# A change to a kernel

A Trainium2 kernel in raw Bass. Each change is traced through the code before it is run; then its result is given, and at the end why.

## The inputs

From the reference program:

~~~python
D_MODEL = 1024
BATCH = 1
SEQ = 256
DEPTH = 2
N_A_LAYERS = DEPTH // 2
N_B_LAYERS = DEPTH - N_A_LAYERS
A_HEADS = 8
A_DK = 128
A_DV = 128
A_KEY_W = A_HEADS * A_DK
A_VAL_W = A_HEADS * A_DV
A_CONV_CH = 2 * A_KEY_W + A_VAL_W
A_IN_W = A_CONV_CH + A_VAL_W + 2 * A_HEADS
CONV_W = 4
CHUNK = 64
B_HEADS = 8
B_DH = 128
B_W = B_HEADS * B_DH
MOBA_BLOCK = 256
MOBA_TOPK = 3
Q_SUB = 32
N_BUCKETS = 32
MAX_DIST = 2048
EPS = 1e-6
N_MIXERS = 2
RET_HEADS = 4
RET_QK_DIM = D_MODEL // RET_HEADS
RET_V_DIM = 2 * D_MODEL // RET_HEADS
RET_QK_WIDTH = RET_HEADS * RET_QK_DIM
RET_WIDTH = RET_HEADS * RET_V_DIM
ROPE_BASE = 10000.0
ATT_HEADS = 16
ATT_HEAD_DIM = 2 * D_MODEL // ATT_HEADS
ATT_WIDTH = ATT_HEADS * ATT_HEAD_DIM
LEFT_CHUNKS = 8
BAND = (LEFT_CHUNKS + 1) * CHUNK
MAX_REL = 2 * CHUNK
N_RET_LAYERS = (DEPTH + 1) // 2
N_ATT_LAYERS = DEPTH // 2
_drawn_inputs = setup_inputs
def setup_inputs(seed=0):
    out = dict(first_inputs(seed))
    for name, value in second_inputs(seed + 1).items():
        if name != "x":
            out[name + "_2"] = value
    return out
def setup_inputs(seed=0):
    import zlib
    import numpy as np
    out = dict(_drawn_inputs(seed))
    spreads = {}
    factors = {'a_norm_g': 4.999,
     'a_out_norm_g': 8.0,
     'kv_norm_g': 8.0,
     'b_norm_g': 8.0,
     'rel_bias': 2.736,
     'final_norm_g': 4.723,
     'att_q_g_2': 7.877,
     'att_k_g_2': 7.725}
    for name, (base, spread) in spreads.items():
        noise = np.random.default_rng([zlib.crc32(name.encode()), seed]).standard_normal(out[name].shape)
        drawn = base * np.exp(spread * noise) if base else spread * noise
        out[name] = jnp.asarray(drawn.astype(out[name].dtype))
    for name, factor in factors.items():
        out[name] = (out[name] * factor).astype(out[name].dtype)
    return out
~~~

## The kernel

This version passes the check below. Parts that the changes do not touch are left out, as marked.

~~~python
import numpy as np
import concourse.bass as bass
from concourse import mybir
from contextlib import ExitStack
P = 128
S = 256
D = 1024
KT = D // P
HEADS = 8
DH = 128
EPS = 1e-6
F32 = mybir.dt.float32
# ... lines 13 to 19 left out
COLS = {}
_at = 0
for _name, _n in (("a_norm", 8), ("kv_norm", 8), ("b_norm", 8), ("final_norm", 8), ("norm2", 16), ("ret_gn", 16),
                  ("att_q", 1), ("att_k", 1), ("a_out", 1), ("conv", 96), ("cond", 8), ("ada_b", 48), ("rows", 2),
                  ("inv_freq", 1)):
    COLS[_name] = _at
    _at += _n
N_COLS = _at
C_IDENT, C_CAUSAL, C_STRICT, C_ONEHOT, N_CONST = 0, 128, 256, 384, 640
LEVELS = 7
N_CHUNKS = 112
RAW = 3
UNITS = 4
ADA_PAIRS = 24
JOB_OUT_A, JOB_B, JOB_OUT_B, JOB_C, JOB_OUT_C, JOB_D, JOB_OUT_D, N_JOBS = 16, 20, 36, 40, 64, 68, 100, 104
def chunks_of(job):
    if job < JOB_OUT_C:
        return [job]
    if job < JOB_D:
        return [JOB_OUT_C + 2 * (job - JOB_OUT_C) + h for h in range(2)]
    if job < JOB_OUT_D:
        return [job + 4]
# ... lines 42 to 47 stand in the diff
    if JOB_B <= c < JOB_OUT_B:
        return c + (0, 1, -1, 0)[(c - JOB_B) % 4]
    return c
def two_blocks(nc, x_in, wts, ada_w, cols_in, const_in, lmask_in, w_ab, rel_b, rel_d, dtab, pos, out,
               scr_b, scr_d):
    ctx = ExitStack()
    with ctx:
        def sb(name, shape, dt=F32):
            return ctx.enter_context(nc.sbuf_tensor(name, shape, dt))
        def sem(name):
            return ctx.enter_context(nc.semaphore(name))
        raw = sb("raw", [P, RAW, KT, 256])
        whi = sb("whi", [P, UNITS, 4, 256], F32R)
        wlo = sb("wlo", [P, UNITS, 4, 256], F32R)
# ... lines 62 to 69 left out
        ring = sb("ada_ring", [P, 2, KT, 128])
        cols = sb("columns", [P, N_COLS])
        cst = sb("cst", [P, N_CONST])
        ones = sb("ones", [P, P])
# ... lines 74 to 77 left out
        mod = sb("mod", [P, 48])
        gsc = sb("gsc", [P, 16])
        gfin = sb("gfin", [P, 8])
# ... lines 81 to 85 left out
        def col(name, k=0):
            return cols[:, COLS[name] + k:COLS[name] + k + 1]
        def A(at, *shape, parts=P):
            n = int(np.prod(shape))
            v = ar[0:parts, at:at + n]
            if len(shape) == 2:
                v = v.rearrange("p (a b) -> p a b", a=shape[0])
            if len(shape) == 3:
                v = v.rearrange("p (a b c) -> p a b c", a=shape[0], b=shape[1])
            return v
# ... lines 96 to 100 left out
        qh, kh, zt = A(0, 8, S), A(2048, 8, S), A(4096, 8, S)
        vr = A(6144, 16, P)
        kdec, qe = A(8192, 8, P), A(9216, 8, P)
        qkd = A(10240, 16, P)
        nt = A(12288, 16, P)
        tt = A(14336, 16, P)
        uu = A(16384, 16, P)
        xsq_a, rs_a = A(14336, 8, S), A(16384, S)
        tt32, uu32, xs32 = E(1024, 16, 32), E(1536, 16, 32), E(2048, 512)
        xs = E(2048, 4, 256)
        ee = [E(3072, 4, P), E(3584, 4, P)]
        ksq = [E(4096, 2, S), E(4608, 2, S)]
        vsil = [E(5120, 2, S), E(5632, 2, S)]
        eg = [E(4096, 2, P), E(4352, 2, P)]
        hf_a = E(6144, 8, S)
        qsq = E(6144, 8, S)
        vn0, vn1, st = A(12288, 8, P), A(13312, 8, P), A(14336, 8, P)
        osq, ors, oof = A(15360, 4, S), A(3072, 4, S), A(8192, 2, S)
# ... lines 119 to 124 stand in the diff
        ecol = sb("ecol", [P, 8])
        gq = sb("gq", [P, KT])[:, :]
        bias_at = 0
        hf, xsq = A(6144, 8, S), A(8192, 8, S)
        qraw, kraw = A(10240, 2, S), A(10752, 2, S)
        qn, kn = A(11264, 2, S), A(11776, 2, S)
        sqb, rsb = A(12288, 4, S), A(13312, 4, S)
        sqh, sql = ohi[:, 12:16, :], olo[:, 12:16, :]
        zs = A(14336, 4, S)
        vs = A(15360, 2, 512)
        ts = A(16384, 2, 384)
        pt = A(17152, 2, 384)
        of = A(8192, 2, S)
        sm = A(17920, 4, 4)
        cost, sint = A(3072, S), A(3328, S)
        dmat = A(3584, 4, 384)
        rt1, rt2 = A(16384, 2, S), A(16896, 2, S)
        sd = A(17408, 384)
        turns = sb("turns", [P, 4, S])
        ang, posi, tr1, tr2 = turns[:, 0, :], turns[:, 1, :].bitcast(I32), turns[:, 2, :], turns[:, 3, :]
        sq4 = A(2048, 4, S)
        zs_c = A(6144, 8, S)
# ... lines 147 to 149 left out
        ps = [ctx.enter_context(nc.psum_tensor(f"ps{i}", [P, 512], F32)) for i in range(8)]
# ... lines 151 to 155 left out
        for lv in range(1, LEVELS):
# ... lines 157 to 160 left out
            if lv >= 5:
                turn_order.append(f"mod{lv - 5}")
        turn_order += [f"sum{i}" for i in range(4)]
        def slot_of_level(lv, g):
            return turn_order.index(f"level{lv}_{g}")
        def slot_of_values(i):
            return turn_order.index(f"values{i}")
        def slot_of_mod(i):
            return turn_order.index(f"mod{i}")
        def slot_of_sum(i):
            return turn_order.index(f"sum{i}")
# ... lines 172 to 181 left out
        def group_banks(g):
            return (ps[0], ps[1], ps[7], ps[2]) if g % 2 else (ps[3], ps[4], ps[5], ps[6])
        x_in_sem = sem("x_in")
        cols_in_sem = sem("cols_in")
        const_in_sem = sem("const_in")
        ab_in_sem = sem("ab_in")
        rel_in_sem = sem("rel_in")
        rel_d_in_sem = sem("rel_d_in")
        lmask_in_sem = sem("lmask_in")
        pos_in_sem = sem("pos_in")
        dtab_in_sem = sem("dtab_in")
        ones_ok_sem = sem("ones_ok")
        w_units_sem = sem("w_units")
        hi_ok_sem = sem("hi_ok")
# ... lines 196 to 201 stand in the diff
        m1_add_sem = sem("m1_add")
        ss_ok_sem = sem("ss_ok")
        ss_read_sem = sem("ss_read")
        rs_ok_sem = sem("rs_ok")
        hf_ok_sem = sem("hf_ok")
        hh_ok_sem = sem("hh_ok")
        xg_hi_sem = sem("xg_hi")
        xg_lo_sem = sem("xg_lo")
        z0_scaled_sem = sem("z0_scaled")
        h_ok_sem = sem("h_ok")
        dve_own_sem = sem("dve_own")
        ab_ok_sem = sem("ab_ok")
        rows_ok_sem = sem("rows_ok")
        rowsT_ok_sem = sem("rowsT_ok")
# ... lines 216 to 259 left out
        ada_used_sem = sem("ada_used")
        ada_mul_sem = sem("ada_mul")
        mod_ok_sem = sem("mod_ok")
# ... lines 263 to 294 left out
        def _(sp):
            sp.dma_start(x[:, 0:4, :], x_in[:, 0:4, :]).then_inc(x_in_sem, 16)
            sp.dma_start(x[:, 4:8, :], x_in[:, 4:8, :]).then_inc(x_in_sem, 16)
            sp.dma_start(cols[:, :], cols_in).then_inc(cols_in_sem, 16)
            for c in range(N_CHUNKS):
# ... lines 300 to 302 left out
                if c == 0:
                    sp.dma_start(cst[:, :], const_in).then_inc(const_in_sem, 16)
                    sp.dma_start(A(6144, 8, 16), w_ab).then_inc(ab_in_sem, 16)
                    sp.dma_start(mask_in, lmask_in).then_inc(lmask_in_sem, 16)
                    sp.dma_start(A(8192, 8, parts=32), rel_b).then_inc(rel_in_sem, 16)
                for n in range(ADA_PAIRS):
                    if c == (ADA_AT[n - 1] + 3 if n else 8):
                        sp.wait_ge(ada_mul_sem, n)
                        sp.dma_start(ring[:, :, :, :].rearrange("p u a b -> p u (a b)"), ada_w[2 * n:2 * n + 2].rearrange("u p f -> p u f")).then_inc(ada_in_sem, 16)
# ... lines 312 to 315 left out
            for n in range(4):
                J = JOB_OUT_D + n
# ... lines 318 to 321 left out
        def _(pool):
            pool.memset(ones[:, :], 1.0).then_inc(ones_ok_sem, 1)
# ... lines 324 to 351 left out
            pool.tensor_scalar(fd[:, 0:127], fd[:, 127:254], 0.0, fd[:, 127:128], ALU.mult, ALU.add).then_inc(fd_ok_sem, 1)
            pool.tensor_scalar(fd[:, 384:512], fd[:, 255:383], 0.0, fd[:, 383:384], ALU.mult, ALU.add).then_inc(fd_ok_sem, 1)
# ... lines 354 to 364 left out
            pool.tensor_scalar(tr1, ang, float(1.0 / (2 * np.pi)), 12582912.0, ALU.mult, ALU.add).then_inc(rope_in_sem, 1)
# ... lines 366 to 379 left out
            pool.tensor_scalar(ang, ang, float(np.pi / 2), None, ALU.add).then_inc(rope_in_sem, 1)
# ... lines 381 to 383 left out
            pool.tensor_tensor(tr2, tr2, ang, ALU.add).then_inc(rope_in_sem, 1)
# ... lines 385 to 388 left out
            bias_b = A(bias_at, 8, 384)
# ... lines 390 to 393 left out
            bias_d = A(bias_at, 16, 384)
# ... lines 395 to 401 left out
        def _(pe):
            own_ss = [0]
            def mm(o, l, r, start, stop, skip=True):
                return pe.matmul(o, l, r, start=start, stop=stop, skip_group_check=skip)
# ... lines 406 to 410 left out
            def job(J, form, hi, lo, ready=None, split=None, at={}, heads=2, ready_sem=h_ok_sem):
# ... lines 412 to 414 left out
                for n, c in enumerate(cs):
                    for half in range(2):
                        unit = 2 * c + half
                        pe.wait_ge(lo_ok_sem, unit + 1)
                        for kk in range(4):
# ... lines 420 to 427 left out
                            for t in range(2):
                                w = slice(t * P, t * P + P)
                                for a, (ws, hs) in enumerate(((whi, hi), (whi, lo), (wlo, hi))):
                                    first = n == 0 and k == 0 and t == 0 and a == 0
                                    last = n == len(cs) - 1 and k == KT - 1 and a == 2
                                    if form == "T":
                                        m = mm(bank[:, t, :], ws[:, unit % UNITS, kk, w], hs[:, kx, :], first, last)
                                    else:
                                        m = mm(bank[:, t, :], hs[:, kx, w], ws[:, unit % UNITS, kk, :], first, last)
                        m.then_inc(w_units_sem, 1)
            def sums(src, n, width, cnt_sem, cnt):
                pe.wait_ge(ss_read_sem, own_ss[0])
                for t in range(n):
                    if cnt_sem is not None:
                        pe.wait_ge(cnt_sem, cnt(t))
                    m = mm(ssb[:, 0:width], ones[:, :], src(t), t == 0, t == n - 1)
                m.then_inc(ss_ok_sem, 1)
                own_ss[0] += 1
            def ada(n, bank=ps[7]):
                pe.wait_ge(ada_mul_sem, n + 1)
# ... lines 448 to 455 stand in the diff
                        pe.wait_ge(mod_ok_sem, n - 2)
                        ada(n)
            def keep_warm(n):
                for _ in range(n):
                    mm(ps[5][:, 0:P], ones[:, :], ones[:, :], True, True)
            pe.wait_ge(ones_ok_sem, 6)
            keep_warm(16)
            sums(lambda t: xsq_a[:, 4 * (t // 2) + t % 2, :], 4, S, sq_ok_sem, lambda t: t // 2 + 1)
            keep_warm(8)
            pe.wait_ge(const_in_sem, 16)
            def key_sums(i):
                pe.wait_ge(ksq_ok_sem, i + 1)
                for hh in range(2):
                    for c in range(2):
                        n = 8 * c + 2 * i + hh
                        m = mm(ps[7][:, n:n + 1], ksq[i % 2][:, hh, c * P:c * P + P], ones[:, 0:1], True, True)
                m.then_inc(ss_col_sem, 1)
            for i in range(4):
                job(2 * i, "T", hhi, hlo, ready=0 if i == 0 else None)
                if i == 0:
                    pe.wait_ge(ab_in_sem, 16)
                    for k in range(KT):
                        m = mm(ps[3][0:16, 0:S], A(6144, 8, 16)[:, k, :], hf_a[:, k, :], k == 0, k == KT - 1)
                    m.then_inc(ab_ok_sem, 1)
                    pe.wait_ge(rel_in_sem, 16)
                    mm(ps[4][0:8, 0:S], A(8192, 8, parts=32), onehot, True, True).then_inc(bias_ps_sem, 1)
# ... lines 482 to 489 left out
            def parts(J, s0, s1):
                for s in range(s0, s1):
# ... lines 492 to 496 left out
                    for t in range(2):
                        for a, (ws, hs) in enumerate(((whi, hhi), (whi, hlo), (wlo, hhi))):
                            m = mm(v2(pj[J % 2])[:, t, :], ws[:, unit % UNITS, s % 4, t * P:t * P + P], hs[:, s, :],
# ... lines 500 to 502 left out
            def decay_rows(p):
# ... lines 504 to 506 left out
                for hh in range(2):
                    h = 2 * p + hh
                    m = mm(ps[2 + 3 * (p % 2)][:, hh * S:hh * S + S], ident[0:16, h:h + 1].to_broadcast([16, P]), r16[:, 0, :], hh == 0, False)
                m.then_inc(gb_ok_sem, 1)
            def masked(p):
                pe.wait_ge(eg_ok_sem, p + 1)
                mm(ps[2 + 3 * (p % 2)][:, :], ident_r[:, :], causal_r[:, :].unsqueeze(1).to_broadcast([P, 4, P]), False, True).then_inc(mask_acc_sem, 1)
            def products(p, q):
# ... lines 515 to 519 left out
                for c in range(2):
                    for hh in range(2):
                        o = slice((2 * c + hh) * P, (2 * c + hh) * P + P)
                        sc = slice(c * P, c * P + P)
                        m = mm(b[:, o], kh[:, 2 * p + hh, sc], (qh if q else kh)[:, 2 * p + hh, sc], c == 0 and hh == 0, True)
# ... lines 525 to 546 left out
            def first_products(lv, c0):
                left = left_of(lv) if lv < 5 else lambda v: v
                n = 16 if lv < 5 else 32
                for m16 in range(16):
                    o = slice(c0 + m16 * n, c0 + m16 * n + n)
                    for k, r in steps_of(lv):
                        m = mm(ps[2 + k][block_of(r), o], nt[block_of(k), m16, block_of(r)], left(tt32[block_of(k), m16, :]), m16 == 0, True)
                return m
            def second_products(lv, c0):
                n = 16 if lv < 5 else 32
                for m16 in range(16):
                    o, i = slice(c0 + m16 * n, c0 + m16 * n + n), slice(m16 * n, m16 * n + n)
                    for _, r in steps_of(lv):
                        m = mm(ps[2 + r][block_of(r), o], uu32[block_of(r), m16, :], xs32[block_of(r), i], m16 == 0, True)
# ... lines 561 to 569 left out
            for lv in range(1, LEVELS):
# ... lines 571 to 573 left out
                if last:
                    pe.wait_ge(tt_diag_sem, 1)
                    for g in range(4):
                        for m4 in range(4):
                            o = slice(m4 * 64, m4 * 64 + 64)
                            m = mm(ps[2 + g][64:P, o], nt[0:64, 4 * g + m4, 64:P], tt[0:64, 4 * g + m4, 0:64], m4 == 0, True)
# ... lines 580 to 604 left out
                if last:
                    for g in range(4):
# ... lines 607 to 610 left out
                        for m4 in range(4):
                            o = slice(m4 * 64, m4 * 64 + 64)
                            to = slice(256 + m4 * 64, 256 + m4 * 64 + 64)
                            m = mm(b[0:64, to], xs[64:P, g, o], uu[64:P, 4 * g + m4, 64:P], m4 == 0, True)
# ... lines 615 to 620 left out
            for p in range(4):
                pe.wait_ge(u_ok_sem, p + 1)
                for hh in range(2):
                    m = mm(ps[2 + p][:, hh * P:hh * P + P], uu[:, 4 * p + hh, :], vr[:, 4 * p + hh, :], hh == 0, True)
                m.then_inc(un_ok_sem, 1)
            for p in range(4):
                pe.wait_ge(vn_ok_sem, p + 1)
                for hh in range(2):
                    m = mm(ps[2 + p][:, S + hh * P:S + hh * P + P], kdec[:, 2 * p + hh, :], vn0[:, 2 * p + hh, :], hh == 0, True)
                m.then_inc(st_ok_sem, 1)
            for p in range(4):
                pe.wait_ge(stv_sem, p + 1)
                for hh in range(2):
                    m = mm(ps[2 + p][:, hh * P:hh * P + P], kh[:, 2 * p + hh, P:S], st[:, 2 * p + hh, :], hh == 0, True)
                m.then_inc(ks_ok_sem, 1)
            for p in range(4):
                pe.wait_ge(rhs_ok_sem, p + 1)
                for hh in range(2):
                    m = mm(ps[2 + p][:, S + hh * P:S + hh * P + P], uu[:, 4 * p + 2 + hh, :], vr[:, 4 * p + 2 + hh, :], hh == 0, True)
                m.then_inc(vn1_ok_sem, 1)
            def outputs(p):
                b = ps[2 + p]
                pe.wait_ge(vn1v_sem, p + 1)
                for hh in range(2):
                    h = 2 * p + hh
                    mm(b[:, hh * S:hh * S + P], vn0[:, h, :], qkd[:, 4 * p + hh, :], hh == 0, False)
                    mm(b[:, hh * S + P:hh * S + S], st[:, h, :], qe[:, h, :], False, False)
                    m = mm(b[:, hh * S + P:hh * S + S], vn1[:, h, :], qkd[:, 4 * p + 2 + hh, :], False, hh == 1)
                m.then_inc(o_ok_sem, 1)
            def output_sums(p):
                pe.wait_ge(osq_ok_sem, p + 1)
                mm(taken(slot_of_sum(p))[:, :], ones[:, :], osq[:, 2 * (p % 2):2 * (p % 2) + 2, :], True, True).then_inc(os_ok_sem, 1)
# ... lines 653 to 658 left out
            def out_tiles(J, k0, k1, split):
                for k in range(k0, k1):
# ... lines 661 to 667 left out
                    for t in range(2):
                        for a, (ws, hs) in enumerate(((whi, ohi), (whi, olo), (wlo, ohi))):
                            m = mm(v2(pj[J % 2])[:, t, :], ws[:, unit % UNITS, k % 4, t * P:t * P + P], hs[:, k, :],
                                   k == 0 and t == 0 and a == 0, k == KT - 1 and a == 2)
                return m
            for k in range(0, KT, 2):
                m = out_tiles(JOB_OUT_A, k, k + 2, 0)
                if k == 0:
                    output_sums(2)
                if k == 2:
                    m.then_inc(w_units_sem, 1)
                if k == 6:
                    m.then_inc(w_units_sem, 2)
                m = out_tiles(JOB_OUT_A + 1, k, k + 2, 0)
                if k == 0:
                    output_sums(3)
            m.then_inc(w_units_sem, 1)
            ada(ADA_EARLY - 1)
# ... lines 686 to 692 stand in the diff
                mm(ssb[:, :], ones_r[:, :], sqh[:, 2 * k:2 * k + 2, :], True, False)
                mm(ssb[:, :], ones_r[:, :], sql[:, 2 * k:2 * k + 2, :], False, True).then_inc(ss_ok_sem, 1)
                own_ss[0] += 1
            def scores(i, soft0, q_ready):
                q_ready()
                pe.wait_ge(t_soft_sem, 2 * (soft0 + i))
                for hh in range(2):
                    mm(ps[3 + hh][:, 0:256], qn[:, hh, P:S], kn[:, hh, :], True, False)
                    m = mm(ps[3 + hh][:, 256:384], qn[:, hh, 0:P], kn[:, hh, 0:P], False, True)
                    m.then_inc(s_ok_sem, 1)
            def attend(J0, pairs, soft0, o0, h_q, h_kv, normed, ready, extra):
                def turn(i):
                    pe.wait_ge(p_soft_sem, soft0 + i + 1)
                    if soft0 == 0:
                        pe.wait_ge(ss_read_sem, own_ss[0])
                    for hh in range(2):
                        if soft0 == 4 and hh and 1 <= i < 5:
                            pe.wait_ge(mod_ok_sem, 18 + i)
# ... lines 711 to 715 left out
                def mix(i):
                    pe.wait_ge(pT_v_sem, 2 * (soft0 + i) + 2)
                    Jv = J0 + 4 * i + 3
                    pe.wait_ge(bank_free[Jv % 2], Jv // 2 - 5)
                    pe.wait_ge(o_split_sem, o0 + i)
                    for hh in range(2):
                        mm(ps[6][:, hh * S:hh * S + S], vs[:, 0, hh * P:hh * P + P], pt[:, hh, 0:256], hh == 0, False)
                        m = mm(ps[6][:, hh * S + P:hh * S + S], vs[:, 1, hh * P:hh * P + P], pt[:, hh, 256:384], False, hh == 1)
# ... lines 724 to 727 left out
                for i in range(pairs):
                    J = J0 + 4 * i
# ... lines 730 to 750 left out
                    extra(J + 3)
                    if normed:
                        scores(i, soft0, lambda: pe.wait_ge(qk_ok_sem, 2 * i + 2))
                    else:
                        scores(i, soft0, lambda: banks_copied(J))
                return lambda: turn(pairs - 1), lambda: mix(pairs - 1)
            turn_last, mix_last = attend(JOB_B, 4, 0, 4, (hhi, hlo), (ohi[:, 8:16, :], olo[:, 8:16, :]), False, 8, ada_after)
            out_tiles(JOB_OUT_B, 0, 4, 4).then_inc(w_units_sem, 1)
            out_tiles(JOB_OUT_B, 4, 6, 4)
            turn_last()
            out_tiles(JOB_OUT_B + 1, 0, 2, 4)
            mix_last()
            out_tiles(JOB_OUT_B + 1, 2, 6, 4)
            out_tiles(JOB_OUT_B, 6, 8, 4).then_inc(w_units_sem, 2)
# ... lines 765 to 770 stand in the diff
                for Jv in (JOB_C + 6 * h + 4, JOB_C + 6 * h + 5):
                    pe.wait_ge(bank_free[Jv % 2], Jv // 2 - 5)
                pe.wait_ge(sd_ok_sem, h + 1)
                pe.wait_ge(o_split_sem, 8 + 2 * h)
                for t in range(4):
                    b = ps[3 + t // 2]
                    c0 = (t % 2) * S
                    mm(b[:, c0:c0 + S], vs[:, 0, t * P:t * P + P], sd[:, 0:256], t % 2 == 0, False)
                    m = mm(b[:, c0 + P:c0 + S], vs[:, 1, t * P:t * P + P], sd[:, 256:384], False, t % 2 == 1)
                m.then_inc(o_ok_sem, 1)
            def sums_c(h):
                if h < 3:
                    sums(lambda t: sq4[:, t, :], 2, S, o_add_sem, lambda t: h + 1)
                else:
                    sums(lambda t: sq4[:, t, :], 4, S, o_sq_sem, lambda t: h + 1)
            for h in range(4):
# ... lines 787 to 797 left out
                else:
                    sums(lambda t: xsq[:, 6 + t, :], 2, S, m1_add_sem, lambda t: 2)
                pe.wait_ge(rope_ok_sem, 2 * h + 2)
                pe.wait_ge(sd_ok_sem, h)
                for kt in range(2):
                    mm(ps[5][:, 0:256], kn[:, kt, 0:P], qn[:, kt, :], kt == 0, False)
                    m = mm(ps[5][:, 256:384], kn[:, kt, P:S], qn[:, kt, P:S], False, kt == 1)
                m.then_inc(sc_ok_sem, 1)
                job(J + 3, "T", hhi, hlo)
                ada_after(J + 3)
                job(J + 4, "S", hhi, hlo)
                ada_after(J + 4)
                job(J + 5, "S", hhi, hlo)
                ada_after(J + 5)
            mix_c(3)
            for J in range(JOB_OUT_C, JOB_D):
                if J == JOB_OUT_C:
                    job(J, "T", ohi, olo, split=8, at={4: lambda: sums_c(3)})
# ... lines 816 to 821 stand in the diff
            for J in range(JOB_OUT_D, N_JOBS):
                if J == JOB_OUT_D:
                    job(J, "T", ohi, olo, split=16, at={8: turn_last, 12: mix_last})
                else:
                    job(J, "T", ohi, olo)
        @block.scalar
        def _(act):
            ss_n = [0]
            def ln_exp_set():
                act.add_instruction(mybir.InstLoadActFuncSet(name=nc.get_next_instruction_name(), act_func_set_id=6, ins=[], outs=[]))
            def high(c, halves=range(2)):
                if c >= N_CHUNKS:
                    return
                for half in halves:
# ... lines 836 to 861 left out
            def square_x(J0, gain=None):
                for n in range(4):
                    J = J0 + n
                    if J0 == JOB_OUT_C:
                        for c in chunks_of(J)[0 if n else 1:]:
                            high(c + 1)
                    elif n != 1:
                        high(max(J, J0 + 1) + 1)
                    if n == 3:
                        high(chunks_of(J0 + 4)[0] + 1, range(1))
                    bank_taken(act, J)
                    if J0 == JOB_OUT_A:
                        for t in (2 * n, 2 * n + 1):
                            act.activation(hhi[:, t, :], x[:, t, :], ACT.Copy, scale=col("b_norm", t)).then_inc(xg_hi_sem, 1)
                    if gain is None:
                        act.activation(xsq[:, 2 * n:2 * n + 2, :], x[:, 2 * n:2 * n + 2, :], ACT.Square).then_inc(sq_ok_sem, 1)
                    else:
                        for t in (2 * n, 2 * n + 1):
                            m = act.activation(xsq[:, t, :], x[:, t, :], ACT.Square, scale=gain(t))
                        m.then_inc(sq_ok_sem, 1)
# ... lines 882 to 889 left out
            act.activation(gq, cols[:, COLS["final_norm"]:COLS["final_norm"] + KT], ACT.Square).then_inc(gq_ok_sem, 1)
            act.wait_ge(cols_in_sem, 16)
            act.activation(sil[:, :], cols[:, COLS["cond"]:COLS["cond"] + KT], ACT.Silu).then_inc(sil_ok_sem, 1)
# ... lines 893 to 911 left out
            for J in range(8):
# ... lines 913 to 918 left out
                if J == 1:
# ... lines 920 to 923 left out
                    act.activation(rcol[:, :], cols[0:16, COLS["rows"] + 1:COLS["rows"] + 2], ACT.Exp)
# ... lines 925 to 932 left out
                    act.activation(ones_r[:, :], ones[:, :], ACT.Copy).then_inc(const_r_sem, 1)
# ... lines 934 to 1006 left out
            high(JOB_OUT_A + 1)
# ... lines 1008 to 1026 left out
            square_x(JOB_OUT_A)
            def attend(J0, pairs, soft0, v0, normed):
# ... lines 1029 to 1043 left out
                for i in range(pairs):
                    J = J0 + 4 * i
# ... lines 1046 to 1072 left out
                    if not normed:
# ... lines 1074 to 1078 left out
                        continue
# ... lines 1080 to 1102 left out
                split_c(J0 + 4 * pairs, 1)
# ... lines 1104 to 1112 left out
            square_x(JOB_OUT_B, gain=lambda t: gq[:, t:t + 1])
# ... lines 1114 to 1118 left out
            split_h(3, hf, hhi, shift=lambda t: mod[:, t:t + 1], tiles=range(4))
            high(JOB_C + 1, range(1, 2))
            split_h(3, hf, hhi, shift=lambda t: mod[:, t:t + 1], tiles=range(4, 8))
            for n in range(4):
                act.activation(xsq[:, 2 * n:2 * n + 2, :], x[:, 2 * n:2 * n + 2, :], ACT.Square).then_inc(m1_sq_sem, 1)
            for h in range(5):
# ... lines 1125 to 1145 left out
                else:
                    if h == 4:
                        high(JOB_OUT_C + 1)
# ... lines 1149 to 1159 left out
            square_x(JOB_OUT_C)
            rsqrt(rsb[:, 0, :], S, 1.0 / D)
            split_h(4, hf, hhi, shift=lambda t: mod[:, 24 + t:25 + t], tiles=range(4))
            high(chunks_of(JOB_D)[0] + 1, range(1, 2))
            split_h(4, hf, hhi, shift=lambda t: mod[:, 24 + t:25 + t], tiles=range(4, 8))
            attend(JOB_D, 8, 4, 12, True)
            for c in range(chunks_of(JOB_OUT_D)[1], N_CHUNKS):
                high(c + 1)
        @block.vector
        def _(dve):
            steps = [0]
            def own(ins):
                steps[0] += 1
                ins.then_inc(dve_own_sem, 1)
            rs_n = [0]
            def low(c, halves=range(2)):
                if c >= N_CHUNKS:
                    return
# ... lines 1178 to 1184 stand in the diff
                for half in halves:
                    unit = 2 * c + half
                    dve.wait_ge(hi_ok_sem, unit + 1)
                    dve.tensor_tensor(wlo[:, unit % UNITS, :, :], raw[:, c % RAW, 4 * half:4 * half + 4, :],
                                      whi[:, unit % UNITS, :, :].bitcast(F32), ALU.subtract).then_inc(lo_ok_sem, 1)
            def lows(J):
                for c in chunks_of(J):
                    low(c + 1)
            def sums_done(J):
                dve.wait_ge(w_units_sem, 2 * chunks_of(J)[-1] + 2)
            def bank(J):
                return v2(pj[J % 2])
            def next_rs():
                rs_n[0] += 1
# ... lines 1199 to 1201 left out
            def prepare(prep, gain, shift, f, rs, hi, lo, between=None, after=3):
                def lo_part(t):
# ... lines 1204 to 1206 left out
                    else:
                        dve.scalar_tensor_tensor(out=lo[:, t, :], in0=f[:, t, :], scalar=shift(t), in1=hi[:, t, :].bitcast(F32), op0=ALU.add, op1=ALU.subtract).then_inc(h_ok_sem, 1)
# ... lines 1209 to 1216 left out
            def split_o(src, tile, n):
                dve.wait_ge(dve_own_sem, steps[0])
                r = slice(tile, tile + n)
                own(dve.tensor_copy(ohi[:, r, :], src))
                dve.wait_ge(dve_own_sem, steps[0])
                return dve.tensor_tensor(olo[:, r, :], src, ohi[:, r, :].bitcast(F32), ALU.subtract)
            dve.wait_ge(cols_in_sem, 16)
            for t in range(2):
                dve.wait_ge(xsq_ok_sem, 2 * t + 2)
                dve.tensor_tensor(xsq_a[:, 4 * t:4 * t + 2, :], xsq_a[:, 4 * t:4 * t + 2, :], xsq_a[:, 4 * t + 2:4 * t + 4, :], ALU.add).then_inc(sq_ok_sem, 1)
# ... lines 1227 to 1229 left out
            def conv(J):
# ... lines 1231 to 1233 left out
                for j in (2, 1, 0):
                    c0 = 3 - j
                    for t in range(2):
                        tile = 8 * k + 2 * i + t
                        if j < 2:
                            dve.wait_ge(dve_own_sem, steps[0] - (1 if j or t == 0 else 0))
                        m = dve.scalar_tensor_tensor(out=dst[:, t, c0:S], in0=bank(J)[:, t, 0:S - c0], scalar=col("conv", 4 * tile + j), in1=dst[:, t, c0:S], op0=ALU.mult, op1=ALU.add)
                        if j:
                            own(m)
                m.then_inc(conv_ok_sem, 1)
            def pair_sums(n):
                dve.wait_ge(ada_in_sem, 16 * (n + 1))
                for k in range(KT):
                    b = ring[:, :, k, :]
                    if k < 2:
                        own(dve.tensor_scalar(b, b, sil[:, k:k + 1], None, ALU.mult))
                    else:
# ... lines 1251 to 1259 stand in the diff
                dve.tensor_tensor(mod[:, 2 * n:2 * n + 2], bank[:, 0:2], cols[:, a0:a0 + 2], ALU.add).then_inc(taken, 1)
            def mod_of_slot(n):
                b, free, _ = slot(slot_of_mod(n))
                take_mod(n, b, free)
            def take_values(i):
                b, free, n = slot(slot_of_values(i))
                dve.wait_ge(vT_ok_sem, i + 1)
                for c in range(2):
                    for hh in range(2):
                        k = 8 * c + 2 * i + hh
                        m = dve.tensor_scalar(vr[:, 4 * i + 2 * c + hh, :], b[:, (2 * c + hh) * P:(2 * c + hh) * P + P], hc[:, 4, k:k + 1], None, ALU.mult)
                m.then_inc(free, 1)
            dve.wait_ge(ones_ok_sem, 6)
            for J in range(8):
                low(J + 1)
                conv(J)
                if J == 0:
                    dve.wait_ge(ab_ok_sem, 1)
                    own(dve.tensor_scalar(rt16[:, 0, :], ps[3][0:16, 0:S], cols[0:16, COLS["rows"]:COLS["rows"] + 1], None, ALU.add))
                    dve.wait_ge(dve_own_sem, steps[0])
# ... lines 1280 to 1282 left out
                if J == 2:
                    dve.wait_ge(rowsv_sem, 2)
                    own(dve.scalar_tensor_tensor(out=rt16[:, 2, :], in0=rt16[:, 0, :], scalar=0.0, in1=rt16[:, 1, :], op0=ALU.max, op1=ALU.add))
                    dve.wait_ge(dve_own_sem, steps[0])
                    dve.tensor_tensor(r16[:, 1, :], rt16[:, 0, :], rt16[:, 2, :], ALU.subtract)
                    own(dve.tensor_scalar(rt16[:, 1, :], rt16[:, 2, :], rcol[:, 0:1], -1.0, ALU.mult, ALU.mult))
                    dve.wait_ge(dve_own_sem, steps[0])
                    for c in range(2):
                        cs = slice(c * P, c * P + P)
                        m = dve.tensor_tensor_scan(r16[:, 0, cs], rt16[:, 3, cs], rt16[:, 1, cs], 0.0, ALU.mult, ALU.add)
# ... lines 1293 to 1302 left out
            dve.wait_ge(dve_own_sem, steps[0])
# ... lines 1304 to 1382 left out
            low(JOB_OUT_A + 1)
            dve.wait_ge(scr_out_sem, 32)
            def add_q(i):
# ... lines 1386 to 1388 left out
                dve.tensor_tensor(osq[:, p2, :], osq[:, p2, :], qsq[:, 2 * i:2 * i + 2, :], ALU.add).then_inc(osq_ok_sem, 1)
            add_q(0)
            add_q(1)
            for i in range(4):
                if i == 1:
                    add_q(2)
                    add_q(3)
                p2 = slice(2 * (i % 2), 2 * (i % 2) + 2)
                dve.wait_ge(ors_ok_sem, i + 1)
                dve.wait_ge(o_split_sem, i)
                own(dve.scalar_tensor_tensor(out=oof[:, :, :], in0=v2(ps[2 + i]), scalar=col("a_out"), in1=ors[:, p2, :], op0=ALU.mult, op1=ALU.mult))
                dve.wait_ge(dve_own_sem, steps[0])
                if i == 3:
                    dve.wait_ge(bank_free[1], 2)
                own(dve.tensor_tensor(oof[:, :, :], oof[:, :, :], zt[:, 2 * i:2 * i + 2, :], ALU.mult))
                split_o(oof[:, :, :], 2 * i, 2).then_inc(o_split_sem, 1)
            def add_x(J0, gate=None, before_last=None):
                for n in range(4):
# ... lines 1407 to 1412 stand in the diff
                    elif n == 0:
                        low(J0 + 2, range(1))
                    elif n > 1:
                        low(J + 1)
                    if n == 3 and J0 < JOB_OUT_D:
                        low(chunks_of(J0 + 4)[0] + 1, range(1))
                    sums_done(J)
                    if gate is None:
                        dve.tensor_tensor(x[:, 2 * n:2 * n + 2, :], bank(J), x[:, 2 * n:2 * n + 2, :], ALU.add).then_inc(bank_free[J % 2], 1)
                        if n == 0:
                            low(J0 + 2, range(1, 2))
                        if J0 == JOB_OUT_A:
                            for m in (n - 1, n) if n == 3 else (n - 1,):
                                for t in range(2 * m, 2 * m + 2) if m >= 0 else ():
                                    dve.wait_ge(xg_hi_sem, t + 1)
                                    dve.wait_ge(bank_free[(JOB_OUT_A + m) % 2], (JOB_OUT_A + m) // 2 - 5)
                                    dve.scalar_tensor_tensor(out=hlo[:, t, :], in0=x[:, t, :], scalar=col("b_norm", t), in1=hhi[:, t, :].bitcast(F32), op0=ALU.mult, op1=ALU.subtract).then_inc(xg_lo_sem, 1)
                    else:
                        for t in range(2):
                            k = 2 * n + t
                            m = dve.scalar_tensor_tensor(out=x[:, k, :], in0=bank(J)[:, t, :], scalar=mod[:, gate + k:gate + k + 1], in1=x[:, k, :], op0=ALU.mult, op1=ALU.add)
                        m.then_inc(bank_free[J % 2], 1)
            def attend(J0, pairs, soft0, bias, normed):
                def scores_in(i):
                    si = soft0 + i
                    for hh in range(2):
                        dve.wait_ge(s_ok_sem, 2 * si + hh + 1)
                        dve.wait_ge(pT_ok_sem, max(2 * si + hh - 1, 0))
                        own_ts = dve.scalar_tensor_tensor(out=ts[:, hh, :], in0=ps[3 + hh][:, 0:384], scalar=DH ** -0.5, in1=bias[:, 2 * i + hh, :], op0=ALU.mult, op1=ALU.add)
# ... lines 1442 to 1450 left out
                def scale_p(i):
                    for hh in range(2):
# ... lines 1453 to 1455 left out
                        dve.wait_ge(dve_own_sem, steps[0])
# ... lines 1457 to 1459 left out
                def finish(i):
                    dve.wait_ge(o_ok_sem, soft_o + i + 1)
                    dve.wait_ge(o_split_sem, (16 if normed else 4) + i)
                    Jz = J0 + 4 * i + (2 if normed else 1)
# ... lines 1464 to 1467 left out
                for i in range(pairs):
                    J = J0 + 4 * i
                    if i:
                        lows(J)
                        if normed and 2 <= i < 6:
                            take_mod(18 + i)
# ... lines 1474 to 1495 left out
                low(chunks_of(J0 + 4 * pairs)[0] + 1)
                finish(pairs - 1)
            add_x(JOB_OUT_A, before_last=lambda: take_mod(ADA_EARLY - 1))
# ... lines 1499 to 1515 left out
            sums_done(JOB_B + 1)
            dve.tensor_tensor(zs[:, 0:2, :], bank(JOB_B + 1), wide(rsb[:, 0, :], 2), ALU.mult).then_inc(z0_scaled_sem, 1)
            dve.wait_ge(z0_scaled_sem, 1)
            low(JOB_B + 3)
            for t in range(KT):
                lo_of(2, t, "b_norm", hhi, hlo)
            dve.wait_ge(bias_ok_sem, 128)
            attend(JOB_B, 4, 0, A(bias_at, 8, 384), False)
            def scaled_gain(l):
                own(dve.scalar_tensor_tensor(out=gsc[:, 8 * l:8 * l + 8], in0=mod[:, 24 * l + 8:24 * l + 16], scalar=1.0, in1=cols[:, COLS["norm2"] + 8 * l:COLS["norm2"] + 8 * l + 8], op0=ALU.add, op1=ALU.mult))
            def gains_of_c():
                for n in range(ADA_EARLY - 1):
                    dve.wait_ge(slot(slot_of_mod(n))[1], slot(slot_of_mod(n))[2] + 1)
                dve.wait_ge(mod_ok_sem, 6)
# ... lines 1530 to 1536 stand in the diff
            def final_x(t):
                own(dve.scalar_tensor_tensor(out=x[:, t, :], in0=x[:, t, :], scalar=col("final_norm", t), in1=rsb[:, 2, :], op0=ALU.mult, op1=ALU.mult))
            dve.wait_ge(fin_rope_sem, 3)
            dve.wait_ge(dtab_in_sem, 16)
            def finish_c(h, b):
                if b == 0:
                    next_rs()
                dve.wait_ge(o_split_sem, 8 + 2 * h + b)
                own(dve.tensor_tensor(of[:, :, :], v2(ps[3 + b]), wide(rsb[:, 0, :], 2), ALU.mult))
                dve.wait_ge(dve_own_sem, steps[0])
                for t in range(2):
                    k = 2 * b + t
                    own(dve.scalar_tensor_tensor(out=of[:, t, :], in0=of[:, t, :], scalar=col("ret_gn", 4 * h + k), in1=zs_c[:, 4 * (h % 2) + k, :], op0=ALU.mult, op1=ALU.mult))
                split_o(of[:, :, :], 4 * h + 2 * b, 2).then_inc(o_split_sem, 1)
            def add_squares(h):
                dve.wait_ge(o_sq_sem, h + 1)
                dve.tensor_tensor(sq4[:, 0:2, :], sq4[:, 0:2, :], sq4[:, 2:4, :], ALU.add).then_inc(o_add_sem, 1)
            for h in range(4):
                J = JOB_C + 6 * h
                for k, to in enumerate((qn, kn)):
# ... lines 1557 to 1566 left out
                    dve.wait_ge(dve_own_sem, steps[0])
                    dve.wait_ge(bank_free[(J + k) % 2], (J + k) // 2 - 5)
                    dve.tensor_tensor(to[:, 0, :], rt1[:, 0, :], rt2[:, 1, :], ALU.subtract)
                    dve.tensor_tensor(to[:, 1, :], rt2[:, 0, :], rt1[:, 1, :], ALU.add).then_inc(rope_ok_sem, 1)
                if h == 0:
                    for n in range(2):
                        dve.wait_ge(m1_sq_sem, 4)
                        dve.wait_ge(m1_add_sem, n)
                        if n == 0:
                            dve.tensor_tensor(xsq[:, 4:8, :], xsq[:, 0:4, :], xsq[:, 4:8, :], ALU.add).then_inc(m1_add_sem, 1)
                        else:
                            dve.tensor_tensor(xsq[:, 6:8, :], xsq[:, 4:6, :], xsq[:, 6:8, :], ALU.add).then_inc(m1_add_sem, 1)
# ... lines 1579 to 1583 left out
                        dve.wait_ge(r1_ok_sem, 1)
                    final_x(4 * h - 4)
                    final_x(4 * h - 3)
                lows(J + 3)
                dve.wait_ge(sc_ok_sem, h + 1)
                dve.wait_ge(o_ok_sem, 8 + h)
                dve.tensor_tensor(sd, ps[5][:, 0:384], dmat[:, h, :], ALU.mult).then_inc(sd_ok_sem, 1)
                lows(J + 4)
                if h:
                    finish_c(h - 1, 0)
                lows(J + 5)
                if h:
                    finish_c(h - 1, 1)
            low(JOB_OUT_C + 1)
# ... lines 1598 to 1604 stand in the diff
            next_rs()
            prepare(4, lambda t: gsc[:, 8 + t:9 + t], lambda t: mod[:, 24 + t:25 + t], hf, rsb[:, 0, :], hhi, hlo)
            low(chunks_of(JOB_D)[0] + 1, range(1, 2))
            dve.wait_ge(bias_ok_sem, 256)
            dve.wait_ge(boot_sem, 2)
            attend(JOB_D, 8, 4, A(bias_at, 16, 384), True)
            dve.wait_ge(mod_ok_sem, 22)
            add_x(JOB_OUT_D, gate=40)
def shape_tables():
    import math
    cst = np.zeros((P, N_CONST), np.float32)
    cst[:, C_IDENT:C_IDENT + P] = np.eye(P)
    j, i = np.arange(P)[:, None], np.arange(P)[None, :]
    cst[:, C_CAUSAL:C_CAUSAL + P] = np.where(i >= j, 0, NEG)
# ... lines 1619 to 1640 left out
def laid_out(z):
# ... lines 1642 to 1684 left out
    cols = np.concatenate([down(z["a_norm_g"][0]), down(z["kv_norm_g"]), down(z["b_norm_g"][0]), down(z["final_norm_g"]),
# ... lines 1686 to 1688 left out
    return {
# ... lines 1690 to 1692 left out
        "cols": cols,
# ... lines 1694 to 1716 left out
~~~

## The check

Each version is built for the chip and then run in the instruction-level simulator with its race detector on. The run must end, and the outputs must be finite and agree with the reference within bounds. A version can fail by a data race, a semaphore race, a deadlock, NaN or inf, wrong values, a read of memory that it has not written, or a refusal by the build. The simulator fills memory that was never written with NaN and refuses most reads of bytes that still belong to an earlier tile.

## Change 1, to the kernel above

~~~diff
--- before.py
+++ after.py
@@ -42,6 +42,7 @@
     return [JOB_OUT_D + 4 + 2 * (job - JOB_OUT_D) + h for h in range(2)]
 ADA_AT = [13, 14, 15, 25, 27, 29, 31, 33, 35, 42, 44, 46, 48, 50, 52, 54, 56, 58, 60, 62, 78, 82, 86, 90]
 ADA_EARLY = 3
+ADA_GROUPS = (range(5, 9), range(16, 20))
 def laid_at(c):
     if c < 12:
         return 3 * (c // 2) + 1 - c % 2 if c < 8 else 3 * (c - 8) + 2
@@ -119,6 +120,7 @@
         r16 = sb("r16", [16, 2, S])
         rt16 = A(9216, 4, S, parts=16)
         ada_sum = sb("ada_sum", [P, 2, P])
+        ada_kept = A(10240, 8, P)
         lmask = sb("lmask", [P, LEVELS, 256], U8)
         mask_in = A(8704, LEVELS * 64).bitcast(I32)
         hc = sb("hc", [P, 6, 16])
@@ -196,6 +198,7 @@
         lo_ok_sem = sem("lo_ok")
         sq_ok_sem = sem("sq_ok")
         xsq_ok_sem = sem("xsq_ok")
+        xsq_add_sem = sem("xsq_add")
         o_add_sem = sem("o_add")
         gq_ok_sem = sem("gq_ok")
         m1_sq_sem = sem("m1_sq")
@@ -448,8 +451,17 @@
                 for u in range(2):
                     m = mm(bank[:, u:u + 1], ada_sum[:, u, :], ones[:, 0:1], True, True)
                 m.then_inc(ada_used_sem, 1)
+            def ada_group(i):
+                first = ADA_GROUPS[i][0]
+                pe.wait_ge(ada_mul_sem, first + 4)
+                pe.wait_ge(mod_ok_sem, first - 2)
+                for u in range(8):
+                    m = mm(ps[7][:, u:u + 1], ada_kept[:, u, :], ones[:, 0:1], True, True)
+                m.then_inc(ada_used_sem, 4)
             def ada_after(J):
                 for n in range(ADA_EARLY, ADA_PAIRS):
+                    if n in ADA_GROUPS[0] or n in ADA_GROUPS[1]:
+                        continue
                     if ADA_AT[n] == (J + 3 if J >= JOB_D else J):
                         if J >= JOB_D:
                             pe.wait_ge(pT_v_sem, 2 * (4 + (J - JOB_D) // 4))
@@ -686,7 +698,8 @@
             for J in range(JOB_OUT_A + 2, JOB_B):
                 job(J, "T", ohi, olo)
             def x_sums(n):
-                sums(lambda t: xsq[:, t, :], 8, S, sq_ok_sem, lambda t: 4 * n - 2 + t // 2 + 1)
+                pe.wait_ge(xsq_add_sem, 2 * n)
+                sums(lambda t: xsq[:, (0, 1, 6, 7)[t], :], 4, S, sq_ok_sem, lambda t: 4 * n - 2 + (3, 3, 4, 4)[t])
             def head_sums(i, k):
                 pe.wait_ge(ss_read_sem, own_ss[0])
                 pe.wait_ge(sq_lo_sem, 2 * i + k + 1)
@@ -765,6 +778,7 @@
             out_tiles(JOB_OUT_B + 1, 6, 8, 4).then_inc(w_units_sem, 1)
             for J in range(JOB_OUT_B + 2, JOB_C):
                 job(J, "T", ohi, olo)
+            ada_group(0)
             x_sums(2)
             keep_warm(10)
             def mix_c(h):
@@ -816,6 +830,7 @@
                 else:
                     job(J, "T", ohi, olo)
                 ada_after(J)
+            ada_group(1)
             x_sums(3)
             keep_warm(8)
             turn_last, mix_last = attend(JOB_D, 8, 4, 16, (hhi, hlo), (hhi, hlo), True, 32, ada_after)
@@ -1178,7 +1193,7 @@
                 low_only(c, halves)
                 if c in ADA_AT[ADA_EARLY:]:
                     n = ADA_AT.index(c)
-                    if ADA_EARLY < n < 20:
+                    if ADA_EARLY < n < 20 and n - 1 not in ADA_GROUPS[0] and n - 1 not in ADA_GROUPS[1]:
                         take_mod(n - 1)
                     pair_sums(n)
             def low_only(c, halves=range(2)):
@@ -1251,9 +1266,19 @@
                         dve.wait_ge(dve_own_sem, steps[0] - 1)
                         own(dve.scalar_tensor_tensor(out=b, in0=b, scalar=sil[:, k:k + 1], in1=ring[:, :, k - 2, :], op0=ALU.mult, op1=ALU.add))
                 dve.wait_ge(dve_own_sem, steps[0])
-                if n:
-                    dve.wait_ge(ada_used_sem, n)
-                dve.tensor_tensor(ada_sum[:, :, :], ring[:, :, 6, :], ring[:, :, 7, :], ALU.add).then_inc(ada_mul_sem, 1)
+                if n in ADA_GROUPS[0] or n in ADA_GROUPS[1]:
+                    i = n - (5 if n < 16 else 16)
+                    to = ada_kept[:, 2 * i:2 * i + 2, :]
+                else:
+                    to = ada_sum[:, :, :]
+                    if n:
+                        dve.wait_ge(ada_used_sem, n)
+                dve.tensor_tensor(to, ring[:, :, 6, :], ring[:, :, 7, :], ALU.add).then_inc(ada_mul_sem, 1)
+            def take_group(i):
+                n = ADA_GROUPS[i][0]
+                dve.wait_ge(ada_used_sem, n + 4)
+                a0 = COLS["ada_b"] + 2 * n
+                dve.tensor_tensor(mod[:, 2 * n:2 * n + 8], ps[7][:, 0:8], cols[:, a0:a0 + 8], ALU.add).then_inc(mod_ok_sem, 4)
             def take_mod(n, bank=ps[7], taken=mod_ok_sem):
                 dve.wait_ge(ada_used_sem, n + 1)
                 a0 = COLS["ada_b"] + 2 * n
@@ -1407,6 +1432,11 @@
                     J = J0 + n
                     if n == 3 and before_last is not None:
                         before_last()
+                    if n >= 2 and J0 < JOB_OUT_D:
+                        i = (JOB_OUT_A, JOB_OUT_B, JOB_OUT_C).index(J0)
+                        dve.wait_ge(sq_ok_sem, 4 * i + 2 + n)
+                        dve.wait_ge(xsq_add_sem, 2 * i + n - 2)
+                        dve.tensor_tensor(xsq[:, 0:2, :], xsq[:, 0:2, :], xsq[:, 2 * n - 2:2 * n, :], ALU.add).then_inc(xsq_add_sem, 1)
                     if J0 >= JOB_OUT_C:
                         for c in chunks_of(J)[0 if n else 1:]:
                             low(c + 1)
@@ -1530,7 +1560,9 @@
                 scaled_gain(0)
                 dve.wait_ge(dve_own_sem, steps[0])
                 own(dve.tensor_tensor(gfin[:, :], gsc[:, 0:8], cols[:, COLS["final_norm"]:COLS["final_norm"] + 8], ALU.mult))
-            add_x(JOB_OUT_B, before_last=gains_of_c)
+            add_x(JOB_OUT_B)
+            take_group(0)
+            gains_of_c()
             next_rs()
             prepare(3, lambda t: gfin[:, t:t + 1], lambda t: mod[:, t:t + 1], hf, rsb[:, 1, :], hhi, hlo)
             low(JOB_C + 1, range(1, 2))
@@ -1598,7 +1630,8 @@
             finish_c(3, 0)
             finish_c(3, 1)
             dve.wait_ge(mod_ok_sem, 10)
-            add_x(JOB_OUT_C, gate=16, before_last=lambda: take_mod(19))
+            add_x(JOB_OUT_C, gate=16)
+            take_group(1)
             dve.wait_ge(mod_ok_sem, 18)
             scaled_gain(1)
             dve.wait_ge(dve_own_sem, steps[0])
~~~

### Trace

**Step 1. The diff, in order.**
- `ADA_GROUPS`: pairs 5–8 and 16–19.
- `ada_kept = A(10240, 8, P)`: arena words 10240–11263.
- `xsq_add_sem`: new semaphore.
- `ada_group(i)`: PE, eight matmuls into `ps[7]` columns 0–7, `ada_used_sem` +4. `ada_after` skips grouped pairs.
- `x_sums`: four tiles (0, 1, 6, 7) instead of eight, after `xsq_add_sem`.
- Calls of `ada_group(0)` and `ada_group(1)` before `x_sums(2)` and `x_sums(3)`.
- `low`: skips `take_mod` of grouped pairs.
- `pair_sums`: grouped pairs go to `ada_kept`, without the `ada_used_sem` wait.
- `take_group`: DVE, 8 columns of `mod`, `mod_ok_sem` +4.
- `add_x`: folds `xsq[2:4]` and `xsq[4:6]` into `xsq[0:2]`.
- `gains_of_c` moves behind `add_x(JOB_OUT_B)` and `take_group(0)`; `take_group(1)` replaces `take_mod(19)`.

**Step 2. Counts of `mod_ok_sem`.** Pairs 0 and 1 use slot semaphores, so after `take_mod(n)` the value is n − 1. `low(29)` has n = 5 and takes pair 4, giving 3. `low(31)`, `low(33)`, `low(35)` and `low(42)` (n = 6–9) skip. `ada_group(0)` waits `first - 2` = 3, which is met. `take_group(0)` takes it to 7. `ada(9)` waits 7, so it cannot overwrite `ps[7]` before the group is read. `low(44)` takes pair 9, giving 8. `low(56)` takes pair 15, giving 14, which is what `ada_group(1)` waits for; `take_group(1)` gives 18. `dve.wait_ge(mod_ok_sem, 18)` and `ada(20)` both need 18. The unchanged wait of 10 before gate 16 still means pair 11.

**Step 3. Counts of `ada_used_sem` and `ada_mul_sem`.** After `ada(4)` the first is 5, the group makes it 9, and `take_group(0)` waits 9. `pair_sums(9)` at `low(42)` waits 9, already met. After `ada(15)` it is 16, then 20, and `pair_sums(20)` waits 20. `ada_group` waits `ada_mul_sem` ≥ 9 and ≥ 20, so pairs 0–8 and 0–19 respectively. Every pair still increments `ada_mul_sem` once, on the instruction that last reads the ring, so SP's ring reload stays guarded.

**Step 4. Could `take_group(0)` and PE block each other?** DVE waits for PE to reach `ada_group(0)`, which follows jobs 36–39. Their low parts are all issued inside `add_x`, ahead of `take_group`. Pair 8 is summed at `low(35)`, still inside the B jobs. PE's two waits are therefore met by earlier DVE work. For group 1, chunk 62 precedes 64, so pair 19 is summed before `add_x(JOB_OUT_C)`. No cycle.

**Step 5. The bytes of `ada_kept`.** Who else holds 10240–11263? `qkd` spans 10240–12287, and PE last reads it in `outputs(p)`. DVE's `oof` work waits `ors_ok_sem`, which descends from the output sums, and it comes long before `low(29)`. `hf` ends at 8192, `xsq` at 10240, and `qn` starts at 11264. `qraw` and `kraw` are exactly these words. The suspicion: do the B or C jobs write them? Printed C rope code uses `rt1`, `rt2`, `qn`, `kn`; the unnormed path waits `banks_copied(J)` and its scores read `qn`, `kn`. The copying lines of the B path are left out, so use of `qraw` there cannot be excluded from print, and no printed line shows it. In the D jobs `qraw` becomes live only after sums and scaling that follow `ada_group(1)`.

**Step 6. Reuse between groups.** Pair 16 writes `ada_kept` at `low(56)`. Its earlier reader is `ada_group(0)`, whose last matmul carries the +4. Per the Trainium skill's TensorE page, matmuls complete in program order, so `take_group(0)`'s wait of 9 covers all eight reads before DVE goes on.

**Step 7. `ps[7]` conflicts.** Eight single matmuls with `start` True: each clears the bank's written bits but not data, as the skill's PSUM page says, and none accumulates, so all eight columns survive. Printed B and C uses are `ps[3]`–`ps[6]`; B's `turn` waits `ss_read_sem`, fitting the sums' bank, though its bank lines are left out. In D, `turn` waits `mod_ok_sem` for i = 1–4. What of i = 0? It needs `p_soft_sem`, hence DVE scores issued after DVE waited `mod_ok_sem` ≥ 18. `take_group(1)` has finished reading by then.

**Step 8. The folding adds.** `sq_ok_sem` is 2 after the first two DVE adds, then +4 per `square_x`. For `JOB_OUT_A` (i = 0): n = 2 waits 4, so squares 0 and 1 are done, and it adds `xsq[2:4]`. n = 3 waits 5 and adds `xsq[4:6]`, with its own previous add closed by `xsq_add_sem` ≥ 1. For i = 1 the waits are 8 and 9; for i = 2 they are 12 and 13, over bases 6 and 10. `x_sums(1)` needs `xsq_add_sem` 2 and `sq_ok_sem` 5 then 6; `x_sums(3)` needs 6, and 13 then 14. Tiles 0, 1, 6, 7 then hold all eight squares.

**Step 9. Do these waits deadlock with ACT?** Job set A: before square 1, ACT needs `high(J0 + 2)` and banks J0 and J0 + 1 freed. DVE has freed both before its n = 2 wait. Square 2 needs `high(J0 + 3)`, which wants chunk J0 + 1 consumed (its lows are done), and bank J0 + 2, freed by DVE at n = 2. ACT's `high` for n = 3 comes after square 2. Set C: before square 2, `high(70)` needs PE through chunk 68, whose low was issued at n = 1. Progress holds.

**Step 10. Later writers of `xsq`.** `of` shares 8192–8703 with `xsq[0:2]`, and ACT's `m1_sq` squares overwrite all of it. Both come after the inverse root, which follows `ss_ok_sem`; PE raised that after waiting `xsq_add_sem`. Reads by DVE and PE are thus ordered first.

**Step 11. The moved gains.** `scaled_gain(0)` reads `mod[:, 8:16]`, pairs 4–7. The wait of 6 is now met only by the +4 to 7. `gfin` is made before `prepare(3, ...)`. `take_group(0)` writes `mod[:, 10:18]` from bias columns 10–17, the same order as u = 0–7. It has one PSUM input and an fp32 SBUF output, which is legal.

**Step 12. Weighing.** No count, bank or lifetime breaks in print. The riskiest access is the write of pairs 5–8 over the `qraw`/`kraw` words. Its reuse is closed by `dve.wait_ge(ada_used_sem, n + 4)`, and its only doubt sits in left-out lines. The forecast is a pass.

Verdict before the run: it passes the check (chance of passing: 83 in 100).

### Result

The version failed with a data race.

~~~text
RaceCondition: Single-core race (core 0)
READ(gfin) without proper synchronization with prior op WRITE(gfin) which is DVE instruction #481, but this READ is only synchronized with DVE instructions through #480.
Prior Instruction I-10418 : DVE TensorTensor wait:S[dve_own]>=153 out=[dt.float32@gfin_set:[[8, 128], [1, 8]]] in=[dt.float32@gsc_set:[[16, 128], [1, 8]], dt.float32@columns_set+24:[[222, 128], [1, 8]]] op=AluOpType.mult  update:S[dve_own]++1
Current Instruction I-10421 : DVE TensorScalarPtr wait:S[h_ok]>=24 out=[dt.float32@arena_set+6144:[[18432, 128], [1, 256]]] in=[dt.float32@x_set:[[2048, 128], [1, 256]], dt.float32@gfin_set:[[8, 128], [1, 1]], dt.float32@arena_set+13568:[[18432, 128], [1, 256]]] op0=AluOpType.mult reverse0=False op1=AluOpType.mult reverse1=False apply_transpose=False is_tensor_scalar_addr=False is_scalar_tensor_tensor=True is_tensor_tensor_scan=False negate_second_output=False  update:S[hf_ok]++1
~~~

## Trying a fix

The message names DVE's `TensorTensor`, instruction #481, writing `gfin` with `dve_own` +1, and a later DVE `TensorScalarPtr` reading `gfin` while ordered only through #480. The writer is the last line of `gains_of_c`; the reader is the first scaling in `prepare(3, ...)`. Its wait, `h_ok` ≥ 24, concerns other data. Queue order alone does not make a DVE write visible to a later DVE read. Before, `before_last=gains_of_c` put the write ahead of the last addition to `x`, whose `bank_free` count led through ACT's square and PE's sums to the inverse root that `next_rs` likely awaits. Calling `gains_of_c()` after `add_x` and `take_group(0)` takes the write off that chain. The repair can wait for the write's own count before `prepare`. The other place, `scaled_gain(1)`, already has such a wait.

~~~diff
--- before.py
+++ after.py
@@ -1564,4 +1564,5 @@
             take_group(0)
             gains_of_c()
+            dve.wait_ge(dve_own_sem, steps[0])
             next_rs()
             prepare(3, lambda t: gfin[:, t:t + 1], lambda t: mod[:, t:t + 1], hf, rsb[:, 1, :], hhi, hlo)
~~~

The wait reads `steps[0]` after `gains_of_c` has counted the `gfin` write, so every read in `prepare(3, ...)` follows its completion. All counted increments come from earlier DVE instructions, so it cannot deadlock, and it changes no count or space. The remaining risk is a fault the stop hid: the second group's use of words 10240 to 11263 during the C jobs, or the folded squares of `JOB_OUT_C`. The traced counts hold for both, so a pass is likely. Chance of passing: 88 in 100.

The patched version passed the check.

The patched version passed, so the run confirms that the missing order on `gfin` was what stopped the check, and that the forecast's two feared places hold in the simulator; it was not run on a chip. The added wait cures the fault. It gives up only letting `next_rs()` begin before the `gfin` write completes, and keeps the whole change. The part about `next_rs` rests on left-out lines, as its likely says.

## Why change 1 failed

The deciding rule is on the Trainium skill's VectorE page: issue order does not make a same-engine read-after-write safe, and a just-written per-partition scalar was read stale on trn2. Before the change, the last `add_x` tile's increment, issued after the gains, protected these lines, likely through ACT and PE. Whether a chip would go wrong is open: the inverse-root wait may come late enough to hide the hazard, but does not order it.

The trace in hindsight. Step 11 went wrong. It says "`gfin` is made before `prepare(3, ...)`", which takes issue order on DVE for completion, and it checked only the count on `mod_ok_sem`, the column order and operand legality. The printed code gave the sign: inside `gains_of_c` the `gsc` write is followed by `dve.wait_ge(dve_own_sem, steps[0])` before it is read, while the `gfin` write is `own(...)` with no such wait behind it. The sums that feed the root depend on `sq_ok_sem` and `xsq_add_sem`, whose printed increments depend only on DVE work issued before the moved gains, so they cannot cover that write. The counts of steps 2 and 3 hold but say nothing of `gfin`; step 12's verdict falls with step 11. Step 4 is wrong in one detail that changes nothing: `low(chunks_of(J0 + 4 * pairs)[0] + 1)` issues the low part of chunk 37 in `attend`, so not all low parts of jobs 36–39 are issued inside `add_x`, though all are ahead of `take_group`.

To carry over. When a block of VectorE writes is moved later, up against its reader, check which semaphore wait still covers its last write: the old order may have come from increments of instructions that used to follow it.
